# A change to a kernel

A Trainium2 kernel in raw Bass. Each change is traced through the code before it is run; then its result is given, and at the end why.

## The inputs

From the reference program:

~~~python
D_MODEL = 1024
BATCH = 1
SEQ = 256
DEPTH = 2
N_MIXERS = 2
HEAD_DIM = 64
N_HEADS = D_MODEL // HEAD_DIM
N_RWKV = (DEPTH + 1) // 2
N_MOBA = DEPTH // 2
DECAY_LORA = max(32, int(round(1.8 * D_MODEL ** 0.5 / 32)) * 32)
AAA_LORA = max(32, int(round(1.8 * D_MODEL ** 0.5 / 32)) * 32)
GATE_LORA = max(32, int(round(0.6 * D_MODEL ** 0.8 / 32)) * 32)
GN_EPS = HEAD_DIM * 1e-5
MOBA_BLOCK = 256
MOBA_TOPK = 3
Q_CHUNK = 128
ROPE_THETA = 10000.0
D_FF = -(-8 * D_MODEL // (3 * 256)) * 256
ALPHA = (2 * DEPTH) ** 0.25
BETA = (8 * DEPTH) ** -0.25
LN_EPS = 1e-5
DEPTH_2 = 1
N_MEM = 256
CONV_CH = D_MODEL
CONV_WIDTH = 31
N_HEADS_2 = 8
HEAD_DIM_2 = D_MODEL // N_HEADS_2
ATTN_W = N_HEADS_2 * HEAD_DIM_2
IDX_HEADS = 8
IDX_DIM = 64
TOPK_MAX = 256
Q_BLOCK = 128
X_HEADS = 4
X_HEAD_DIM = 128
X_W = X_HEADS * X_HEAD_DIM
D_FF_2 = 4 * D_MODEL
EPS = 1e-6
IN_SIZES = (CONV_CH, CONV_CH, ATTN_W, ATTN_W, ATTN_W, IDX_HEADS * IDX_DIM, IDX_DIM, IDX_HEADS, D_MODEL, D_MODEL)
def setup_inputs(seed=0):
    out = dict(first_inputs(seed))
    for name, value in second_inputs(seed + 1).items():
        if name != "x":
            out[name + "_2"] = value
    return out
def setup_inputs(seed=0):
    import zlib
    import numpy as np
    out = dict(_drawn_inputs(seed))
    spreads = {}
    factors = {'rwkv_w1': 5.401,
     'rwkv_w2': 5.311,
     'rwkv_a0': 4.056,
     'rwkv_k_k': 5.147,
     'rwkv_k_a': 3.688,
     'rwkv_gn_g': 3.933,
     'rwkv_gn_b': 6.626,
     'norm_mix_g_2': 3.373,
     'b_gate_2': 8.0,
     'conv_b_2': 3.853,
     'conv_ln_g_2': 7.099,
     'conv_ln_b_2': 7.965,
     'norm_x_g_2': 8.0,
     'norm_mem_g_2': 8.0,
     'norm_ffn_g_2': 9.617,
     'norm_final_g_2': 8.093}
    for name, (base, spread) in spreads.items():
        noise = np.random.default_rng([zlib.crc32(name.encode()), seed]).standard_normal(out[name].shape)
        drawn = base * np.exp(spread * noise) if base else spread * noise
        out[name] = __import__('jax').numpy.asarray(drawn.astype(out[name].dtype))
    for name, factor in factors.items():
        out[name] = (out[name] * factor).astype(out[name].dtype)
    return out
~~~

## The kernel

This version passes the check below. Parts that the changes do not touch are left out, as marked.

~~~python
from contextlib import ExitStack
import numpy as np
import concourse.bass as bass
from concourse import mybir
F32 = mybir.dt.float32
F32R = mybir.dt.float32r
ALU = mybir.AluOpType
ACT = mybir.ActivationFunctionType
AX = mybir.AxisListType.X
C = 1024
T = 256
KT = 8
# ... lines 13 to 49 left out
    same = (p // 64) == (f // 64)
# ... lines 51 to 66 left out
        self.engine, self.sem, self.n = engine, sem, 0
# ... lines 68 to 115 left out
def build(nc, a, out):
    ctx = ExitStack()
    with ctx:
# ... lines 119 to 121 left out
        Hb = ctx.enter_context(nc.sbuf_tensor("Hb", [128, 2048], F32))
        with nc.sbuf_tensor("SL", [128, 2048], F32R) as SL, nc.sbuf_tensor("XH", [128, 2048], F32R) as XH:
# ... lines 124 to 127 left out
        VX = ctx.enter_context(nc.sbuf_tensor("VX", [128, 2, 512], F32))
        ST = ctx.enter_context(nc.sbuf_tensor("ST", [128, 512], F32))
        HV = ctx.enter_context(nc.sbuf_tensor("HV", [128, 32], F32))
        with nc.sbuf_tensor("PA", [128, NPA], F32) as PA:
# ... lines 132 to 137 left out
        with nc.sbuf_tensor("PF", [128, 2048], F32) as PF, nc.sbuf_tensor("HH", [128, 2, 512], F32R) as HH, \
                nc.sbuf_tensor("HL", [128, 2, 512], F32R) as HL:
            pass
        with nc.sbuf_tensor("PK", [128, 6384], F32), nc.sbuf_tensor("KL", [128, 2048], F32R) as KL:
            pass
        PH = ctx.enter_context(nc.sbuf_tensor("PH", [128, NPA - NLOW], F32))
        PS = [ctx.enter_context(nc.psum_tensor(f"PS{i}", [128, 512], F32)) for i in range(8)]
        def sem(n):
            return ctx.enter_context(nc.semaphore(n))
# ... lines 147 to 155 left out
        s_kq, s_nm, s_nr, s_rs_, s_gr, s_gk = (sem(n) for n in ("k_sq", "k_norm_mm", "k_norm", "r_out", "r_decayed", "k_decayed"))
        s_ks, s_yp, s_bm, s_bv = (sem(n) for n in ("k_scaled", "rk_out", "bonus_mm", "bonus_out"))
# ... lines 158 to 160 left out
        s_rh, s_rr, s_sv, s_sa, s_st, s_ss = (sem(n) for n in ("rhs_mm", "rhs", "solve_mm", "solved", "state_mm", "state"))
        s_ou, s_yy, s_zero = sem("y_mm"), sem("y_out"), sem("zeroed")
# ... lines 163 to 211 left out
        VV = take(2048).rearrange("p (t c) -> p t c", t=2)
        YY = take(2048).rearrange("p (t c) -> p t c", t=2)
        SG = take(512).rearrange("p (m t) -> p m t", m=2)
        AR = take(4096).rearrange("p (m c s t) -> p m c s t", m=8, c=2, s=2)
        BE = take(2048).rearrange("p (m t) -> p m t", m=8)
        KA = take(2048).rearrange("p (m t) -> p m t", m=8)
        DX = take(8)
        take = area(PA, 0)
        BV = PA[:, NLOW - 2048:NLOW].rearrange("p (t c) -> p t c", t=2)
        XX = take(2048).rearrange("p (k t) -> p k t", k=8)
        XM = [take(2048).rearrange("p (k t) -> p k t", k=8) for _ in range(2)]
        P2 = take(2048)
        TW = take(256)
        TA = take(256)
        cs = take(516).rearrange("p (a t) -> p a t", t=129)
        sg, aa0, aa1, qq, kS1 = (take(512) for _ in range(5))
        kS0, rS0, kk0 = (PA[:, 12288 + 512 * n:12800 + 512 * n] for n in range(3))
        take = area(PA, NLOW + 2048)
        EE2 = [take(516).rearrange("p (a t) -> p a t", t=129) for _ in range(2)]
        EI0 = take(512)
        take = area(PA, NLOW + 12808)
        EI1, rS1 = take(512), take(512)
        EI2, kS2, rS2, kk2 = (EI0, EI1), (kS0, kS1), (rS0, rS1), (kk0, PA[:, 0:512])
        RN, POW = ST[:, 192:200], ST[:, 184:192]
        NS = [[Xb[:, 0:432], Xb[:, 432:864], Xb[:, 864:1232], Xb[:, 1232:1664], Hb[:, 0:496]],
              [PA[:, 8192 + o:8192 + o + n] for o, n in ((0, 432), (432, 432), (864, 368), (1232, 432), (1664, 496))]]
        TD = [Hb[:, 512:1024], PA[:, 10368:10880]]
        DB = [v3(Hb[:, 1024:1280], 16), v3(PA[:, 10880:11136], 16)]
        PR = [Hb[:, 1280:1536], PA[:, 11136:11392]]
        XC = [v3(Hb[:, 1792:2048], 16), v3(PA[:, 11392:11648], 16)]
        ROWS = [(14, 13, 12, 11, 10, 9), (8, 7, 6), (5, 4), (3, 2), (1, 0)]
        MEM = PA[:, NPA - 2048:NPA].rearrange("p (t c) -> p t c", t=2)
        MT = PA[:, NPA - 4096:NPA - 2048].rearrange("p (k t) -> p k t", k=8)
        MSQ = PA[:, NPA - 4096:NPA - 2048].rearrange("p (t c) -> p t c", t=2)
        MEM_OUT = [KX[:, u, :] for u in range(4)] + [VX[:, u % 2, 256 * (u // 2):256 * (u // 2) + 256] for u in range(4)]
        MEM_AT = [PS[5][:, 0:256], PS[4][:, 0:256]] * 4
        w2v, a2v = P2[0:64, 0:1024], P2[64:128, 0:1024]
        mid, nmid, em = ST[:, 32:36], ST[:, 36:40], ST[:, 40:44]
        take = area(PA, 0)
        AT = take(8192).rearrange("p (i s t) -> p i s t", i=16, s=4)
# ... lines 252 to 258 stand in the diff
        Xi = Hb[:, :].rearrange("p (g n) -> p g n", g=4)
        XZ = Sb[:, :].rearrange("p (g a n) -> p g a n", g=4, a=2)
        Xq, Zq = XZ[:, :, 0, :], XZ[:, :, 1, :]
        Wq = Xb[:, 0:1024].rearrange("p (g n) -> p g n", g=4)
        i4 = ident.unsqueeze(1).broadcast_to([128, 4, 128])
        m16 = cst('m16').unsqueeze(1).broadcast_to([128, 4, 128])
        blk = cst('blk').rearrange("p (b r) -> p b r", b=4).unsqueeze(1).broadcast_to([128, 2, 4, 16])
        eye16 = cst('eye16').unsqueeze(1).broadcast_to([128, 16, 16])
        def row_at(r):
            b = [r in rows for rows in ROWS].index(True)
            o = sum(16 * (16 - q) for q in ROWS[b] if q > r)
            return b, o, o + 16 * (16 - r)
        def lvl(l):
            off = CST['lvl'][0] + 64 * (l - 4)
            return CB[:, off:off + 64].unsqueeze(1).broadcast_to([128, 4, 64])
# ... lines 274 to 285 stand in the diff
        take = area(PH, 0)
        QQ = take(2048).rearrange("p (k t) -> p k t", k=8)
        KK = take(2048).rearrange("p (k t) -> p k t", k=8)
        V2 = take(2048).rearrange("p (t c) -> p t c", t=2)
        OT = take(2048).rearrange("p (k t) -> p k t", k=8)
        raw = [take(512) for _ in range(2)]
        rc = [take(512) for _ in range(2)]
        TMP = take(3072)
        OTf = OT.rearrange("p k t -> p (k t)")
        cosb = cst('cos').unsqueeze(1).broadcast_to([128, 2, 256])
        sinb = cst('sin').unsqueeze(1).broadcast_to([128, 2, 256])
        take = area(PH, 0)
        UB = take(8 * 286).rearrange("p (k t) -> p k t", k=8)
        CV = take(2048).rearrange("p (k t) -> p k t", k=8)
        Q3 = take(2048).rearrange("p (k t) -> p k t", k=8)
        K3 = take(2048).rearrange("p (k t) -> p k t", k=8)
        V3 = take(2048).rearrange("p (t c) -> p t c", t=2)
        GC = take(2048).rearrange("p (k t) -> p k t", k=8)
        GA = take(2048).rearrange("p (k t) -> p k t", k=8)
        TM3 = take(3072)
        WI = take(16)
        SC = take(384)
        sgb = [TM3[:, i * 512:(i + 1) * 512] for i in range(2)]
        QI = TM3[:, 1024:2048].rearrange("p (k t) -> p k t", k=4)
        KI = TM3[:, 2048:2304]
        RL = [TM3[:, 2304:2688], TM3[:, 2688:3072]]
        CVf = CV.rearrange("p k t -> p (k t)")
        cmean, crst, SQC = K3[:, 0, :], K3[:, 1, :], Q3.rearrange("p k t -> p (k t)")
        AO, MX = (XH, SL), (XH, KL)
        sp = [(0, 128), (128, 384)]
        def hp(h):
            return slice(64 * (h % 2), 64 * (h % 2) + 64)
        class Att:
# ... lines 319 to 334 left out
        A3 = Att(24, 4, lambda h: Q3[:, h, :], lambda h: KX[:, h, :], lambda h, s: VX[:, s, h * 128:h * 128 + 128],
                 lambda h: (slice(0, 128), Q3[:, h, :], True), 1, 128 ** -0.5, False, TM3, (0, 1, 2, 3, 4, 5), None)
        OUTS = {0: 0, 16: 8, 24: 16}
        def wcols(M, c0, n, k0=0, kn=8):
            src = M[k0 * 128:(k0 + kn) * 128, c0:c0 + n].rearrange("(k p) n -> p k n", p=128)
            return (lambda r: r[:, 0:kn * n].rearrange("p (k n) -> p k n", k=kn)), src
        def sync_program(d):
# ... lines 342 to 346 left out
            def gains(name, g_, b_):
                piece(name, (lambda r: r[:, 0:1024], g_.broadcast_to([128, 1024])),
                      (lambda r: r[:, 1024:2048], b_.broadcast_to([128, 1024])))
            def ffn(f, n, units, w_in, w_down):
                for j in range(n + 1):
                    if j < n:
                        for u, un in enumerate(units):
                            piece(f'f{f}{un}{j}', wcols(w_in, u * 256 * n + 256 * j, 256))
                        if j == 1 and f < 2:
                            if f == 0:
                                d.wait_ge(s_yy, 8)
                            else:
                                d.wait_ge(s_pv, 16)
                            for g_, h in ((a['lnmg'], 0), (a['lnmb'], 1)):
                                d.dma_start(GB[:, 1024 * h:1024 * h + 1024], g_[f:f + 1, :].broadcast_to([128, 1024])).then_inc(s_gb, 16)
# ... lines 362 to 442 left out
            piece('nfin', (lambda r: r[:, 0:1024], a['nfin'].broadcast_to([128, 1024])))
# ... lines 444 to 453 left out
        def act_k(k, two=None):
            h, l = two or (AH, AL)
            return h[:, k * 256:k * 256 + 256], l[:, k * 256:k * 256 + 256]
        def act_kt(k, tt, two=None):
# ... lines 458 to 460 left out
        def wsl(name, n, k, c0, c1):
            s = W[name] % NW
            return v3(WH[s], n)[:, k, c0:c1], v3(WL[s], n)[:, k, c0:c1]
        def tensor_program(e):
# ... lines 465 to 527 left out
            def memory_turn(kps):
                e.wait_ge(s_nv, 1)
                e.wait_ge(s_na, 1)
                e.wait_ge(s_yy, 4)
                for kp in kps:
                    if kp >= 2:
                        e.wait_ge(s_mte, kp - 1)
                    for m in range(2):
                        for tt in range(2):
                            k = 2 * kp + m
                            o_ = PS[2 + kp % 2][:, (2 * m + tt) * 128:(2 * m + tt + 1) * 128]
                            t = e.transpose(o_, MEM[:, tt, k * 128:(k + 1) * 128], ident)
# ... lines 540 to 546 left out
            def to_chan(name, src, banks, between=None):
                for tt in range(2):
# ... lines 549 to 558 left out
                    for k in range(8):
                        o_ = PS[banks[k // 2]][:, (2 * (k % 2) + tt) * 128:(2 * (k % 2) + tt + 1) * 128]
                        t = e.transpose(o_, src[:, tt, k * 128:(k + 1) * 128], ident)
# ... lines 562 to 583 left out
            def down(f, n, j, tt, mem_units):
# ... lines 585 to 589 left out
                for h in range(2):
                    for m in range(2):
                        c0 = m * 256 + tt * 128
                        hh = HH[:, j % 2, c0:c0 + 128], HL[:, j % 2, c0:c0 + 128]
# ... lines 594 to 678 left out
            for m, (c0, c1) in enumerate([(0, 128), (128, 160)]):
                for k in range(8):
                    if m == 0:
                        mixed(2, k)
                    t = e.matmul(PS[7 - 4 * m][0:c1 - c0, 0:256], wv[:, k, c0:c1], XM[0][:, k, :], start=k == 0, stop=k == 7)
# ... lines 684 to 697 left out
            def decay(j):
# ... lines 699 to 704 left out
                for m in range(2):
                    c0 = (2 * j + m) * 128
                    e.matmul(PS[4][:, m * 256:m * 256 + 256], w2v[:, c0:c0 + 128], TW[0:64, :], start=True, stop=True)
                    t = e.matmul(PS[5][:, m * 256:m * 256 + 256], a2v[:, c0:c0 + 128], TA[64:128, :], start=True, stop=True)
                t.then_inc(s_dz, 1)
            def bonus(j):
                e.wait_ge(s_yp, j + 1)
                if j:
                    e.wait_ge(s_bv, j)
# ... lines 714 to 718 left out
            def form(half, g, banks):
                for n in range(4):
                    c, h, m, pp = prob(half, g, n)
                    b = banks[n % len(banks)]
                    at = 16 * half + 4 * g + n
                    rhs = AR[pp, m, c, :, :].rearrange("p s t -> p (s t)")
                    if n >= len(banks) or (half == 0 and g):
                        e.wait_ge(s_at, at - len(banks) + 1)
                    e.matmul(PS[b][:, 0:256], BE[pp, m, c * 128:c * 128 + 128], rhs, start=True, stop=True)
                    e.matmul(PS[b][:, 256:512], KA[pp, m, c * 128:c * 128 + 128], rhs, start=True, stop=True).then_inc(s_fm, 1)
# ... lines 729 to 740 left out
            def block_form(half, pair):
# ... lines 742 to 744 left out
                for n in range(4):
                    for t in range(2):
                        c, h, m, pp = prob(half, pair + 2 * t, n)
                        o_ = 256 * t + 128 * (n // 2)
                        x = e.matmul(PS[2 + n % 2][:, o_:o_ + 128], BE[pp, m, c * 128:c * 128 + 128], AR[pp, m, c, 0, :],
# ... lines 750 to 764 left out
            def block_turn(half, g, b):
                e.wait_ge(s_zb, 4 * half + g + 1)
                for n in range(4):
                    ns = slice(n * 64, n * 64 + 64)
                    for q in (slice(0, 64), slice(64, 128)):
                        t = e.matmul(PS[b][q, ns], Zq[q, g, ns], ident[q, q], start=True, stop=True)
                t.then_inc(s_zt, 1)
            decay(0)
            for j in range(4):
                for n, (name, i, slot) in enumerate(((f'k{j}', 4, 0), (f'r{j}', 5, 1))):
                    e.wait_ge(*landed(name))
                    if j:
                        e.wait_ge(*((s_kq, j), (s_rs_, j))[n])
# ... lines 778 to 807 left out
            def invert_w(half, l, g):
# ... lines 809 to 817 left out
                    e.wait_ge(s_xz, at - 3)
                if g >= 2:
                    e.wait_ge(s_wt, at - 1)
                for n in range(4):
                    ns = slice(n * 64, n * 64 + 64)
                    o_ = PS[g % 2][:, ns]
                    if l < 6:
                        for q in (slice(0, 64), slice(64, 128)):
                            t = e.matmul(o_[q, :], AT[q, 4 * g + n, 0, q], Zq[q, g, ns], start=True, stop=True)
                    else:
                        t = e.matmul(o_[64:128, :], AT[0:64, 4 * g + n, 0, 64:128], Zq[0:64, g, ns], start=True, stop=True)
                t.then_inc(s_iw, 1)
            def invert_xz(half, l, g):
                bank = PS[4 + g]
                at = 12 * half + 4 * (l - 4) + g
                e.wait_ge(s_wt, at + 1)
                if l == 4:
                    e.wait_ge(s_xb, 8 if half else g + 1)
                    if half == 0 and g == 2:
                        e.wait_ge(s_bv, 4)
                for n in range(4):
                    ns = slice(n * 64, n * 64 + 64)
                    if l < 6:
                        for q in (slice(0, 64), slice(64, 128)):
                            t = e.matmul(bank[q, ns], Wq[q, g, ns], Xq[q, g, ns], start=True, stop=True)
                    else:
                        t = e.matmul(bank[0:64, ns], Wq[64:128, g, ns], Xi[64:128, g, n * 128 + 64:n * 128 + 128], start=True, stop=True)
                if l < 6:
                    for n in range(4):
                        ns, zs = slice(n * 64, n * 64 + 64), slice(256 + n * 64, 320 + n * 64)
                        for q in (slice(0, 64), slice(64, 128))[0:6 - l]:
                            t = e.matmul(bank[q, zs], Xq[q, g, ns], Wq[q, g, ns], start=True, stop=True)
                t.then_inc(s_ix, 1)
# ... lines 851 to 868 stand in the diff
                for m in range(4):
                    for e_ in range(2):
                        h = 8 * half + 2 * m + e_
                        g, n = (h % 8) // 4, h % 4
                        pp = slice(64 * e_, 64 * e_ + 64)
                        e.matmul(PS[6][pp, m * 64:m * 64 + 64], KTt[:, m, pp], VV[:, 0, h * 64:h * 64 + 64], start=True, stop=False)
                        t = e.matmul(PS[6][pp, m * 64:m * 64 + 64], BT[:, m, pp], SA[:, g, n * 64:n * 64 + 64], start=False, stop=True)
                t.then_inc(s_st, 1)
            def outputs(half, c, parts=(0, 1)):
                for gg in parts:
                    g, b = 2 * c + gg, 2 + gg
                    if c == 1:
                        e.wait_ge(s_sa, 4 * half + g + 1)
                        e.wait_ge(s_rr, 4 * half + g + 1)
# ... lines 883 to 895 stand in the diff
                    b = (4, 5, 0, 1)[2 * tt + h]
                    e.matmul(PS[b][:, :], SG[:, 0, tt * 128:tt * 128 + 128], ring('g2')[:, h * 512:h * 512 + 512], start=True, stop=False)
                    e.matmul(PS[b][:, :], SG[0:32, 1, tt * 128:tt * 128 + 128], ring('g2')[0:32, 1024 + h * 512:1536 + h * 512],
                             start=False, stop=True).then_inc(s_gt, 1)
            e.wait_ge(*landed('g2'))
            e.wait_ge(s_dt, 4)
            gates(0)
            norm_spread(3)
            e.wait_ge(s_kq, 4)
            e.wait_ge(s_rs_, 4)
            gates(1)
            e.wait_ge(s_sn, 5)
            e.wait_ge(s_gta, 2)
            for g in range(4):
                block_turn(0, g, 2 + g)
            e.wait_ge(s_gta, 4)
            e.wait_ge(s_gk, 2)
            e.wait_ge(s_xb, 2)
            for g in range(4):
                form(0, g, [0, 1, 2, 3])
            bonus(3)
            e.wait_ge(s_gk, 4)
            e.wait_ge(s_xb, 4)
            turned(0, [4, 5])
            def turn_y(part):
                for tt in range(2):
                    e.wait_ge(s_yn, 2 * part + tt + 1)
                    for k in range(4 * part, 4 * part + 4):
                        o_ = PS[k // 2][:, (2 * (k % 2) + tt) * 128:(2 * (k % 2) + tt + 1) * 128]
                        t = e.transpose(o_, YY[:, tt, k * 128:(k + 1) * 128], ident)
                        if tt and k % 2:
                            t.then_inc(s_tr, 1)
            for half in range(2):
# ... lines 929 to 958 left out
                if half == 0:
                    e.wait_ge(s_sa, 2)
                    form(1, 0, [0, 1, 5])
                e.wait_ge(s_ss, half + 1)
                e.wait_ge(s_yy, 4 * half + 2)
# ... lines 964 to 982 left out
                e.wait_ge(s_yy, 3)
# ... lines 984 to 992 left out
            e.wait_ge(s_yy, 8)
# ... lines 994 to 1206 left out
            def cross_values(i):
# ... lines 1208 to 1211 left out
                e.matmul(PS[b][:, 0:256], VX[:, 0, i * 128:i * 128 + 128], pt[:, 0:256], start=True, stop=False)
                e.matmul(PS[b][:, 0:256], VX[:, 1, i * 128:i * 128 + 128], pt[:, 256:512], start=False, stop=True).then_inc(s_pv, 1)
# ... lines 1214 to 1242 left out
        def scalar_program(s):
            own_act = Own(s, s_ao)
            hi_n = 0
            def ahead(name, n=2):
                nonlocal hi_n
                while hi_n < len(SPLIT) and RING.index(SPLIT[hi_n]) <= RING.index(name) + n:
# ... lines 1249 to 1251 left out
                    s.activation(WH[hi_n % NW], ring(SPLIT[hi_n]), ACT.Copy, bias=0.0, scale=1.0).then_inc(s_hi, 1)
# ... lines 1253 to 1255 left out
            def y_out(part):
                s.wait_ge(s_tr, 2 * part + 1)
                for m in range(2):
                    t = s.activation(XT[:, 4 * part + m, :], PS[2 * part][:, m * 256:(m + 1) * 256], ACT.Copy, bias=0.0, scale=1.0)
                t.then_inc(s_tca, 1)
                for c in (2 * part, 2 * part + 1):
                    s.wait_ge(s_tcv if c % 2 else s_tca, part + 1)
                    sl = slice(c * 512, c * 512 + 512)
                    s.activation(AH[:, sl], Xb[:, sl], ACT.Copy, bias=0.0, scale=1.0).then_inc(s_th, 1)
            def chan_out(name, dst, banks):
                n = CHAN.index(name)
                g_, b_ = GAINS[name]
                for kp in range(5):
                    if kp in (0, 2):
                        s.wait_ge(s_tr, 4 * n + kp + 1)
                        for m in range(2):
                            k = 2 * kp + m
                            pv = PS[banks[kp]][:, m * 256:(m + 1) * 256]
                            if g_ is None:
                                t = s.activation(dst[:, k, :], pv, ACT.Copy, bias=0.0, scale=1.0)
# ... lines 1276 to 1278 left out
                    if kp:
# ... lines 1280 to 1282 left out
                        s.activation(AH[:, sl], Xb[:, sl], ACT.Copy, bias=0.0, scale=1.0).then_inc(s_th, 1)
            def rounded(src, chunks, scale=1.0, into=AH):
                for c in chunks:
                    sl = slice(c * 512, c * 512 + 512)
                    s.activation(into[:, sl], src[:, sl], ACT.Copy, bias=0.0, scale=scale).then_inc(s_th, 1)
            def sqrt_table():
                s.activation(ST[:, 4:5], cst('ones')[:, 0:1], ACT.Sqrt, bias=0.0, scale=1.0)
            def square(tt, h):
                sl = slice(h * 512, h * 512 + 512)
                o_ = ST[:, 2 * tt + h:2 * tt + h + 1]
                s.activation(S1[:, tt, sl], H[:, tt, sl], ACT.Square, bias=0.0, scale=1.0, accum_out=o_).then_inc(s_sq, 1)
# ... lines 1294 to 1296 left out
            def mem_out(u):
                s.wait_ge(s_mkv, u + 1)
                s.activation(MEM_OUT[u], MEM_AT[u], ACT.Copy, bias=0.0, scale=1.0).then_inc(s_mkvo, 1)
# ... lines 1300 to 1312 left out
            def small(dst, name, banks):
                piece_done(name)
                for m, b in enumerate(banks):
                    t = s.activation(dst[:, 256 * m:256 * m + 256], PS[b][:, 256:512], ACT.Copy, bias=0.0, scale=1.0)
                t.then_inc(s_fc, 1)
            def ffn(f, gated):
                n, at = FFN_N[f], FFN_AT[f]
                for j in range(n + 1):
                    if j < n:
# ... lines 1322 to 1342 left out
                        s.activation(HH[:, j % 2, :], HTf[:, j % 2, :], ACT.Copy, bias=0.0, scale=1.0).then_inc(s_fhh, 1)
                    if j >= 1:
                        ahead(f'f{f}d{j - 1}', 1 if j == n else 2)
            def turned_heads(A, i):
                at = A.at
                if 2 <= i < A.nh + 2:
                    h = i - 2
                    s.wait_ge(s_pt, at + h + 1)
                    s.activation(A.PT[:, h % 2, 0:A.W], PS[A.banks[2 + h % 2]][:, 0:A.W], ACT.Copy, bias=0.0, scale=1.0).then_inc(s_pta, 1)
                if i >= 3:
                    h = i - 3
                    _, dst, last = A.outp(h)
                    if last:
                        s.wait_ge(s_pv, at + h + 1)
                        s.activation(dst, PS[A.banks[4 + (h // A.od) % 2]][:, 0:256], ACT.Copy, bias=0.0, scale=1.0).then_inc(s_oa, 1)
# ... lines 1358 to 1375 left out
            s.activation(TA[64:128, :], PS[6][64:128, 0:256], ACT.Copy, bias=0.0, scale=1.0).then_inc(s_low, 1)
# ... lines 1377 to 1381 left out
            for h in range(2):
                for tt in range(2):
                    s.wait_ge(s_vp, 4 * h + tt + 3)
                    s.activation(VV[:, tt, h * 512:h * 512 + 512], PS[(0, 1, 2, 4)[2 * h + tt]][:, :], ACT.Copy, bias=0.0, scale=1.0).then_inc(s_vv, 1)
# ... lines 1386 to 1398 left out
            def exps(j):
                s.wait_ge(s_mid, j + 1)
                if j >= 2:
                    s.wait_ge(s_yp, j - 1)
                    s.wait_ge(s_gk, j - 1)
# ... lines 1404 to 1408 left out
            def rows_out(half, b):
                n = sum(16 * (16 - r) for r in ROWS[b])
                s.wait_ge(s_se, 5 * half + b + 1)
                s.activation(NS[half][b], PS[2 + b % 2][:, 0:n], ACT.Copy, bias=0.0, scale=1.0).then_inc(s_sn, 1)
            def block_turned(half, g, b):
                s.wait_ge(s_zt, 4 * half + g + 1)
                s.activation(Xq[:, g, :], PS[b][:, 0:256], ACT.Copy, bias=0.0, scale=1.0).then_inc(s_xb, 1)
            decay(0)
            exps(0)
            for j in range(4):
                kS, kk, rS = kS2[j % 2], kk2[j % 2], rS2[j % 2]
                s.wait_ge(s_kr, 2 * j + 1)
                s.activation(kS, PS[0][:, :], ACT.Copy, bias=0.0, scale=1.0)
                for m in range(2):
                    sl = slice(m * 256, m * 256 + 256)
                    t = s.activation(kk[:, sl], PS[0][:, sl], ACT.Copy, bias=0.0, scale=vec('k_k', 2 * j + m))
                own_act(t)
                own_act.done()
                if j:
                    s.wait_ge(s_nb, j)
                s.activation(qq, kk, ACT.Square, bias=0.0, scale=1.0).then_inc(s_kq, 1)
                if j < 3:
                    decay(j + 1)
                    exps(j + 1)
                else:
                    for b in range(4):
                        rows_out(0, b)
                s.wait_ge(s_nr, j + 1)
                s.activation(v3(qq, 64), RN.unsqueeze(2).broadcast_to([128, 8, 64]), ACT.Copy, bias=0.0, scale=1.0).then_inc(s_nq, 1)
                s.wait_ge(s_kr, 2 * j + 2)
                if j >= 2:
                    s.wait_ge(s_bm, j - 1)
                s.activation(rS, PS[1][:, :], ACT.Copy, bias=0.0, scale=1.0).then_inc(s_rs_, 1)
            rows_out(0, 4)
            def turned(half):
                for n, dst in enumerate((BT, KTt)):
                    s.wait_ge(s_tu, 2 * half + n + 1)
                    s.activation(dst.rearrange("p m n -> p (m n)"), PS[n if half else 4 + n][:, :], ACT.Copy, bias=0.0, scale=1.0).then_inc(s_tua, 1)
            def inverted(half, l, g):
                s.wait_ge(s_ix, 12 * half + 4 * (l - 4) + g + 1)
                bank = PS[4 + g]
                if l == 6:
                    t = s.activation(v3(Xi[0:64, g, :], 128)[:, :, 64:128], v3(bank[0:64, 0:256], 64), ACT.Copy, bias=0.0, scale=1.0)
                elif l == 5:
                    s.activation(Zq[0:64, g, :], bank[0:64, 256:512], ACT.Copy, bias=0.0, scale=1.0)
                    for q in (slice(0, 64), slice(64, 128)):
                        t = s.activation(v3(Xi[q, g, :], 128)[:, :, q], v3(bank[q, 0:256], 64), ACT.Copy, bias=0.0, scale=1.0)
                else:
                    t = s.activation(XZ[:, g, :, :].rearrange("p a n -> p (a n)"), bank[:, :], ACT.Copy, bias=0.0, scale=1.0)
# ... lines 1458 to 1478 stand in the diff
            def gn_sqrt(n, c, half):
                va_ = ST[:, 136 + 16 * (2 * c + half):144 + 16 * (2 * c + half)]
                s.wait_ge(s_g3, n)
                s.activation(va_, va_, ACT.Sqrt, bias=0.0, scale=1.0).then_inc(s_g4, 1)
            s.wait_ge(s_bm, 3)
            s.wait_ge(s_gk, 3)
            for tt in range(2):
                for h in range(2):
                    s.wait_ge(s_gt, 2 * tt + h + 1)
                    s.activation(GT_[:, tt, h * 512:h * 512 + 512], PS[(4, 5, 0, 1)[2 * tt + h]][:, :], ACT.Copy, bias=0.0, scale=1.0).then_inc(s_gta, 1)
            for g in range(4):
                block_turned(0, g, 2 + g)
            turned(0)
            lower = Xi[64:128, :, :].rearrange("p g (n c) -> p (g n) c", n=4)[:, :, 0:64]
            s.activation(lower, cst('ones')[64:128, 0:64].unsqueeze(1).broadcast_to([64, 16, 64]), ACT.Copy, bias=0.0, scale=0.0)
            s.wait_ge(s_mem, 16)
            for tt in range(2):
                for h in range(2):
                    sl = slice(h * 512, h * 512 + 512)
                    s.activation(MSQ[:, tt, sl], MEM[:, tt, sl], ACT.Square, bias=0.0, scale=1.0,
                                 accum_out=ST[:, 2 * tt + h:2 * tt + h + 1]).then_inc(s_sq, 1)
            def memory_turned(kps):
                for kp in kps:
                    s.wait_ge(s_mt, kp + 1)
                    for m in range(2):
                        t = s.activation(MT[:, 2 * kp + m, :], PS[2 + kp % 2][:, m * 256:(m + 1) * 256], ACT.Copy,
                                         bias=0.0, scale=vec('nmem', 2 * kp + m))
                    t.then_inc(s_mte, 1)
            for half in range(2):
                for l in range(4, 7):
                    if (half, l) == (0, 5):
                        s.wait_ge(s_rv, 1)
# ... lines 1511 to 1524 left out
                    if (half, l) == (0, 6):
# ... lines 1526 to 1528 left out
                        s.activation(MEM[:, 1, :], MEM[:, 1, :], ACT.Copy, bias=0.0, scale=ST[:, 61:62]).then_inc(s_na, 1)
# ... lines 1530 to 1572 left out
            def rope_raw(u, name):
# ... lines 1574 to 1576 left out
                s.activation(raw[u % 2], PS[4 + u % 4][:, :], ACT.Copy, bias=0.0, scale=1.0).then_inc(s_rw, 1)
            def moba_v(h, banks, name, half_mm):
                for tt in range(2):
                    s.wait_ge(s_ho, half_mm) if tt == 0 else piece_done(name)
                    s.activation(V2[:, tt, h * 512:h * 512 + 512], PS[banks[tt]][:, :], ACT.Copy, bias=0.0, scale=1.0).then_inc(s_v2, 1)
# ... lines 1582 to 1653 left out
            def chan_to(dst, j, name, b):
                piece_done(name)
                s.activation(dst[:, 2 * j:2 * j + 2, :].rearrange("p m t -> p (m t)"), PS[b][:, :], ACT.Copy, bias=0.0, scale=1.0).then_inc(s_q2, 1)
            def dsa_v(h, banks, name, half_mm):
                for tt in range(2):
                    s.wait_ge(s_ho, half_mm) if tt == 0 else piece_done(name)
                    s.activation(V3[:, tt, h * 512:h * 512 + 512], PS[banks[tt]][:, :], ACT.Copy, bias=0.0, scale=1.0).then_inc(s_q2, 1)
# ... lines 1661 to 1667 left out
            s.activation(KI, PS[2][:, 0:256], ACT.Copy, bias=0.0, scale=1.0)
            s.activation(WI.rearrange("p (t n) -> p t n", t=2), v3(PS[2][:, 256:512], 128)[:, :, 120:128], ACT.Copy,
# ... lines 1670 to 1742 left out
            def cross_q(j):
                piece_done(f'xq{j}')
                for m in range(2):
                    t = s.activation(Q3[:, 2 * j + m, :], PS[(6, 4)[m] if j == 0 else 7][:, 256 * m:256 * m + 256], ACT.Copy, bias=0.0, scale=1.0)
# ... lines 1747 to 1755 left out
            def cross_turned(i):
# ... lines 1757 to 1759 left out
                s.activation(A3.PT[:, i % 2, :], PS[2 + i % 2][:, :], ACT.Copy, bias=0.0, scale=1.0).then_inc(s_pta, 1)
            def cross_out(i):
                s.wait_ge(s_pv, 25 + i)
                s.activation(Q3[:, i, :], PS[4 + i % 2][:, 0:256], ACT.Copy, bias=0.0, scale=1.0).then_inc(s_oa, 1)
# ... lines 1764 to 1798 left out
        def vector_program(v):
# ... lines 1800 to 2018 left out
            def decay(j):
# ... lines 2020 to 2025 left out
                else:
                    v.wait_ge(s_zero, 1)
# ... lines 2028 to 2034 left out
            def bonus(j):
# ... lines 2036 to 2039 left out
                per_head = PS[7][:, 0:8].rearrange("p (t h) -> p t h", t=2).unsqueeze(3).broadcast_to([128, 2, 4, 64])
                v.tensor_tensor(heads_(BV), per_head, heads_(VV), ALU.mult).then_inc(s_bv, 1)
            def formed(half, g, banks):
                for n in range(4):
                    v.wait_ge(s_fm, 16 * half + 4 * g + n + 1)
                    v.tensor_tensor(AT[:, 4 * g + n, :, :].rearrange("p s t -> p (s t)"), PS[banks[n % len(banks)]][:, :], cst('atm'), ALU.mult).then_inc(s_at, 1)
                if half:
                    unit(half, g)
            def unit(half, g):
                a_ = AT[:, 4 * g:4 * g + 4, 0, :]
                v.wait_ge(s_at, 16 * half + 4 * g + 4)
                v.tensor_tensor(a_, a_, i4, ALU.add).then_inc(s_ad, 1)
            def carried(j):
                EE = EE2[j % 2]
                v.wait_ge(s_ee, j + 1)
                for m in range(2):
                    v.tensor_tensor(DX[:, 2 * j + m:2 * j + m + 1], EE[:, 2 * m, 128:129], em[:, 2 * m + 1:2 * m + 2], ALU.mult)
            def keys(j):
# ... lines 2058 to 2062 left out
                ARa = AR[:, 2 * j:2 * j + 2, :, 0, :].rearrange("p m c t -> p (m c) t")
# ... lines 2064 to 2080 left out
            def gate_bonus(c):
                gn = ring('gn')
                if c == 0:
                    v.wait_ge(*landed('gn'))
                    v.wait_ge(s_gta, 4)
                    v.wait_ge(s_bv, 4)
# ... lines 2087 to 2113 left out
            def block_wide(half, g):
                own_dve.done()
                for e_ in range(2):
                    o = 8 * (g % 2) + 4 * e_ + 2 * (g // 2)
                    z = Zq[:, g, :].rearrange("p (u e b r) -> p u e b r", u=2, e=2, b=4)[:, :, e_, :, :]
                    xc = XC[half][:, o:o + 2, :].unsqueeze(2).broadcast_to([128, 2, 4, 16])
                    t = v.tensor_tensor(z, xc, blk, ALU.mult)
                t.then_inc(s_zb, 1)
            decay(0)
            for j in range(4):
                carried(j)
                if j >= 2:
                    block(0, 2 * j - 4)
                    block(0, 2 * j - 3)
                if j:
                    keys(j - 1)
                if j >= 2:
                    bonus(j - 2)
                if j < 3:
                    decay(j + 1)
                v.wait_ge(s_nm, j + 1)
                own_dve.done()
                v.tensor_scalar(RN, PS[6][:, 0:8], 1e-24, None, ALU.max).then_inc(s_nx, 1)
            block_inverse(0)
            for g in range(4):
                block_wide(0, g)
            bonus(2)
            keys(3)
            for g in range(4):
                formed(0, g, [0, 1, 2, 3])
                unit(0, g)
            bonus(3)
            def inverse_w(half, l, g):
                v.wait_ge(s_iw, 12 * half + 4 * (l - 4) + g + 1)
                bank = PS[g % 2][:, 0:256]
                if l < 6:
                    t = v.tensor_tensor(v3(Wq[:, g, :], 64), v3(bank, 64), lvl(l), ALU.mult)
                else:
                    t = v.tensor_copy(Wq[64:128, g, :], bank[64:128, :])
# ... lines 2153 to 2163 stand in the diff
                Y3 = v3(Y, 64)
                o_ = 128 + 16 * (2 * c + half)
                mu_, va_ = ST[:, o_:o_ + 8], ST[:, o_ + 8:o_ + 16]
                if step == 0:
                    v.wait_ge(s_yy, 4 * half + 2 * c + 2)
                    own_dve(v.tensor_reduce(mu_, Y3, AX, ALU.add))
                if step == 1:
                    own_dve.done()
                    own_dve(v.tensor_scalar(mu_, mu_, 1.0 / 64, None, ALU.mult))
                    own_dve.done()
                    v.tensor_tensor(Y3, Y3, mu_.unsqueeze(2).broadcast_to([128, 8, 64]), ALU.subtract).then_inc(s_g1, 1)
                if step == 3:
                    v.wait_ge(s_g2, n)
                    own_dve(v.tensor_reduce(va_, v3(SQ, 64), AX, ALU.add))
                    own_dve.done()
                    v.tensor_scalar(va_, va_, 1.0 / 64, GN_EPS, ALU.mult, ALU.add).then_inc(s_g3, 1)
                if step == 5:
                    v.wait_ge(s_g4, n)
                    own_dve(v.reciprocal(va_, va_))
                    own_dve.done()
                    own_dve(v.tensor_tensor(Y3, Y3, va_.unsqueeze(2).broadcast_to([128, 8, 64]), ALU.mult))
                if step == 6:
                    v.wait_ge(s_gtg, c + 1)
                    own_dve.done()
                    own_dve(v.tensor_tensor(Y, Y, GT_[:, c, half * 512:half * 512 + 512], ALU.mult))
                if step == 7:
                    own_dve.done()
                    v.tensor_tensor(Y, Y, BV[:, c, half * 512:half * 512 + 512], ALU.add).then_inc(s_yn, 1)
            for half in range(2):
                for l in range(4, 7):
                    for g in range(4):
                        inverse_w(half, l, g)
# ... lines 2196 to 2397 left out
            for c in range(2):
                cv = CV[:, 4 * c:4 * c + 4, :]
                v.tensor_tensor(cv, cv, cmean.unsqueeze(1).broadcast_to([128, 4, 256]), ALU.subtract).then_inc(s_cc, 1)
# ... lines 2401 to 2407 left out
            for c in range(2):
                cv = CV[:, 4 * c:4 * c + 4, :]
                v.tensor_tensor(cv, cv, crst.unsqueeze(1).broadcast_to([128, 4, 256]), ALU.mult).then_inc(s_cn, 1)
# ... lines 2411 to 2465 left out
            remainder('xo', Q3.rearrange("p k t -> p (k t)"), range(2))
            ahead('xo0')
            v.wait_ge(s_ho, 11)
            add_h(0, 0, XO)
            v.wait_ge(s_ho, 12)
            add_h(0, 1, XO)
            rms_scaled(3, 0)
            piece_done('xo0')
            add_h(1, 0, XO)
            piece_done('xo1')
            add_h(1, 1, XO)
            rms_scaled(3, 1)
            chan_out('nffn', XT, [0, 1, 2, 3])
            ffn(2, False)
            for n in range(4):
                if n == 3:
                    piece_done('f2d15')
                else:
                    v.wait_ge(s_dn, 7 + n)
                add_h(n // 2, n % 2)
                if n % 2:
                    final(n // 2)
        def gpsimd_program(g):
            own_pool = Own(g, s_go)
            own_pool(g.memset(POW, -0.5))
            g.memset(cs[:, :, 0:1], 0.0).then_inc(s_zero, 1)
            for j in range(4):
                ARr = AR[:, 2 * j:2 * j + 2, :, 1, :].rearrange("p m c t -> p (m c) t")
                g.wait_ge(s_nx, j + 1)
                own_pool.done()
                g.tensor_tensor(RN, RN, POW, ALU.pow).then_inc(s_nr, 1)
                g.wait_ge(s_rs_, j + 1)
# ... lines 2498 to 2507 stand in the diff
                    g.wait_ge(*landed('ln1'))
                else:
                    g.wait_ge(s_gb, 16 * (q + 2))
                g.wait_ge(s_ly, 2 * q + 2)
                g.wait_ge(s_lx, q + 1)
                for tt in range(2):
                    g.wait_ge(s_lo, W['mv1s'] + 1 + tt if q == 1 else W[f'f{q // 2}d1'] + 1 + 4 * tt)
                    own_pool(g.tensor_tensor(H[:, tt, :], S1[:, tt, :], gains[:, 0:1024], ALU.mult))
                    if q != 1:
                        g.wait_ge(s_lo, W[f'f{q // 2}d1'] + 3 + 4 * tt)
                    own_pool.done()
                    t = g.tensor_tensor(H[:, tt, :], H[:, tt, :], gains[:, 1024:2048], ALU.add)
                t.then_inc(s_lh, 1)
            h_out(0)
            h_out(1)
            for u in range(8):
                g.wait_ge(s_rw, u + 1)
                if u >= 2:
                    g.wait_ge(s_rp, u - 1)
                g.tensor_tensor(rc[u % 2].rearrange("p (m t) -> p m t", m=2), raw[u % 2].rearrange("p (m t) -> p m t", m=2),
                                cosb, ALU.mult).then_inc(s_rc, 1)
            h_out(2)
            gains = ring('ln3')
            g.wait_ge(*landed('ln3'))
            g.wait_ge(s_ly, 7)
            for h in range(2):
                sl = slice(h * 512, h * 512 + 512)
                own_pool(g.tensor_tensor(H[:, 0, sl], S1[:, 0, sl], gains[:, sl], ALU.mult))
                own_pool.done()
                g.tensor_tensor(H[:, 0, sl], H[:, 0, sl], gains[:, 1024 + h * 512:1536 + h * 512], ALU.add).then_inc(s_h3g, 1)
            g.memset(UB[:, :, 0:30], 0.0).then_inc(s_pad, 1)
        block = ctx.enter_context(nc.Block())
# ... lines 2540 to 2597 left out
~~~

## The check

Each version is built for the chip and then run in the instruction-level simulator with its race detector on. The run must end, and the outputs must be finite and agree with the reference within bounds. A version can fail by a data race, a semaphore race, a deadlock, NaN or inf, wrong values, a read of memory that it has not written, or a refusal by the build. The simulator fills memory that was never written with NaN and refuses most reads of bytes that still belong to an earlier tile. The race detector takes semaphore waits and drains, with what follows from them, as order. Queue order serves between TensorE's matmuls and transposes, except in the row-tile case below; on another engine it does not order a compute instruction's write after an earlier compute instruction's read, whatever the distance. It also counts as data races, when nothing orders them, two engines on one PSUM bank and 32-partition quadrant, reads included; two matmuls from different row tiles of one tiling mode into one bank and quadrant; and two Pool instructions in which different Q7 cores both read or both write the same 16 partitions, the cores being counted from each operand's start partition. A wait on an engine's compute instruction covers its earlier compute instructions. Most reads of SBUF or PSUM bytes last written under another tensor's name are refused, padding included.

## Change 1, to the kernel above

~~~diff
--- before.py
+++ after.py
@@ -252,7 +252,7 @@
         BT = KX[:, 0:2, :].rearrange("p a t -> p (a t)").rearrange("p (m n) -> p m n", m=4)
         KTt = KX[:, 2:4, :].rearrange("p a t -> p (a t)").rearrange("p (m n) -> p m n", m=4)
         RR = VX[:, 0, :].rearrange("p (g n) -> p g n", g=2)
-        SS = VX[:, 1, :].rearrange("p (m e n) -> p m e n", m=4, e=2)
+        SS = VX[:, 1, 0:256].rearrange("p (m n) -> p m n", m=4)
         SA = PA[:, NLOW + 12808:NLOW + 13832].rearrange("p (g n) -> p g n", g=4)
         GT_ = PA[:, 12288:14336].rearrange("p (t c) -> p t c", t=2)
         SQ = AR[:, 0, :, :, :].rearrange("p c s t -> p (c s t)")
@@ -274,12 +274,6 @@
         def prob(half, g, n):
             h = 8 * half + 4 * (g % 2) + n
             return g // 2, h, h // 2, slice(64 * (h % 2), 64 * (h % 2) + 64)
-        def own(ap):
-            q = ap.rearrange("p (q e x) -> p q e x", q=2, e=2)
-            return [q[:, :, e_, 64 * e_:64 * e_ + 64] for e_ in range(2)]
-        def by_head(ap):
-            q = ap.rearrange("p (q e x) -> p q e x", q=2, e=2)
-            return [q[:, :, e_, :] for e_ in range(2)]
         GTf = v3(PF[:, 0:1024], 512)
         HTf = v3(PF[:, 1024:2048], 512)
         GB = PH[:, 4096:6144]
@@ -851,18 +845,16 @@
             def rhs_of(half, g):
                 for n in range(4):
                     c, h, m, pp = prob(half, g, n)
-                    ns = slice(n * 128, n * 128 + 128)
-                    t = e.matmul(PS[g][:, ns], AT[:, 4 * g + n, 2, :], VV[:, c, m * 128:m * 128 + 128], start=True, stop=c == 0)
+                    ns = slice(n * 64, n * 64 + 64)
+                    t = e.matmul(PS[g][:, ns], AT[:, 4 * g + n, 2, :], VV[:, c, h * 64:h * 64 + 64], start=True, stop=c == 0)
                     if c == 1:
-                        t = e.matmul(PS[g][:, ns], AR[:, m, 1, 0, :], SS[:, m - 4 * half, :, :].rearrange("p e n -> p (e n)"),
-                                     start=False, stop=True)
+                        t = e.matmul(PS[g][:, ns], AR[pp, m, 1, 0, :], SS[pp, m - 4 * half, :], start=False, stop=True)
                 t.then_inc(s_rh, 1)
             def solve(half, g):
                 e.wait_ge(s_rr, 4 * half + g + 1)
                 for n in range(4):
-                    q = 128 * (n // 2)
-                    t = e.matmul(PS[4 + g][:, n * 128:n * 128 + 128], Xi[:, g, n * 128:n * 128 + 128], RR[:, g % 2, q:q + 128],
-                                 start=True, stop=True)
+                    ns = slice(n * 64, n * 64 + 64)
+                    t = e.matmul(PS[4 + g][:, ns], Xi[:, g, n * 128:n * 128 + 128], RR[:, g % 2, ns], start=True, stop=True)
                 t.then_inc(s_sv, 1)
             def state(half):
                 e.wait_ge(s_sa, 4 * half + 2)
@@ -883,13 +875,11 @@
                     for n in range(4):
                         _, h, m, pp = prob(half, g, n)
                         i = 4 * g + n
-                        ns = slice(n * 128, n * 128 + 128)
-                        q = 128 * (n // 2)
-                        e.matmul(PS[b][:, ns], AT[:, i, 3, :], VV[:, c, m * 128:m * 128 + 128], start=True, stop=False)
-                        t = e.matmul(PS[b][:, ns], AT[:, i, 1, :], SA[:, g, q:q + 128], start=False, stop=c == 0)
+                        ns = slice(n * 64, n * 64 + 64)
+                        e.matmul(PS[b][:, ns], AT[:, i, 3, :], VV[:, c, h * 64:h * 64 + 64], start=True, stop=False)
+                        t = e.matmul(PS[b][:, ns], AT[:, i, 1, :], SA[:, g, ns], start=False, stop=c == 0)
                         if c == 1:
-                            t = e.matmul(PS[b][:, ns], AR[:, m, 1, 1, :], SS[:, m - 4 * half, :, :].rearrange("p e n -> p (e n)"),
-                                         start=False, stop=True)
+                            t = e.matmul(PS[b][:, ns], AR[pp, m, 1, 1, :], SS[pp, m - 4 * half, :], start=False, stop=True)
                     t.then_inc(s_ou, 1)
             def gates(tt):
                 for h in range(2):
@@ -1458,21 +1448,15 @@
                 t.then_inc(s_xz, 1)
             def rhs_out(half, g):
                 s.wait_ge(s_rh, 4 * half + g + 1)
-                for o_, i_ in zip(by_head(RR[:, g % 2, :]), own(PS[g][:, :])):
-                    t = s.activation(o_, i_, ACT.Copy, bias=0.0, scale=1.0)
-                t.then_inc(s_rr, 1)
+                s.activation(RR[:, g % 2, :], PS[g][:, 0:256], ACT.Copy, bias=0.0, scale=1.0).then_inc(s_rr, 1)
             def solved(half, g):
                 s.wait_ge(s_sv, 4 * half + g + 1)
-                for o_, i_ in zip(by_head(SA[:, g, :]), own(PS[4 + g][:, :])):
-                    t = s.activation(o_, i_, ACT.Copy, bias=0.0, scale=1.0)
-                t.then_inc(s_sa, 1)
+                s.activation(SA[:, g, :], PS[4 + g][:, 0:256], ACT.Copy, bias=0.0, scale=1.0).then_inc(s_sa, 1)
             def outputs(half, c):
                 for gg in range(2):
                     s.wait_ge(s_ou, 4 * half + 2 * c + gg + 1)
                     c0 = half * 512 + gg * 256
-                    for o_, i_ in zip(by_head(YY[:, c, c0:c0 + 256]), own(PS[2 + gg][:, :])):
-                        t = s.activation(o_, i_, ACT.Copy, bias=0.0, scale=1.0)
-                    t.then_inc(s_yy, 1)
+                    s.activation(YY[:, c, c0:c0 + 256], PS[2 + gg][:, 0:256], ACT.Copy, bias=0.0, scale=1.0).then_inc(s_yy, 1)
             def gn_square(n, c, half):
                 s.wait_ge(s_g1, n)
                 s.activation(SQ, YY[:, c, half * 512:half * 512 + 512], ACT.Square, bias=0.0, scale=1.0).then_inc(s_g2, 1)
@@ -2153,11 +2137,8 @@
                 t.then_inc(s_wt, 1)
             def state(half):
                 v.wait_ge(s_st, half + 1)
-                v.wait_ge(s_zero, 2)
-                for m in range(4):
-                    for e_ in range(2):
-                        pp = slice(64 * e_, 64 * e_ + 64)
-                        t = v.tensor_scalar(SS[pp, m, e_, :], PS[6][pp, m * 64:m * 64 + 64], DX[pp, 4 * half + m:4 * half + m + 1], None, ALU.mult)
+                t = v.tensor_tensor(SS, PS[6][:, 0:256].rearrange("p (m n) -> p m n", m=4),
+                                    DX[:, 4 * half:4 * half + 4].unsqueeze(2).broadcast_to([128, 4, 64]), ALU.mult)
                 t.then_inc(s_ss, 1)
             def group_norm(n, c, half, step):
                 Y = YY[:, c, half * 512:half * 512 + 512]
@@ -2498,10 +2479,6 @@
                 g.tensor_tensor(ARr, v3(rS2[j % 2], 128), EE2[j % 2][:, :, 1:129], ALU.mult).then_inc(s_gr, 1)
                 g.wait_ge(s_ks, j + 1)
                 g.tensor_tensor(KA[:, 2 * j:2 * j + 2, :].rearrange("p m t -> p (m t)"), kS2[j % 2], EI2[j % 2], ALU.mult).then_inc(s_gk, 1)
-            g.wait_ge(s_gk, 4)
-            g.wait_ge(s_bv, 4)
-            g.wait_ge(s_rs_, 4)
-            g.memset(SS, 0.0).then_inc(s_zero, 1)
             def h_out(q):
                 gains = ring('ln1') if q == 1 else GB
                 if q == 1:
~~~

### Trace

1. Hunks in order.
- `SS`: from all 512 columns of `VX[:, 1, :]` as (m, e, n) to columns 0:256 as (m, n).
- `own` and `by_head` are deleted.
- `rhs_of`: per-head width 128 becomes 64 in `PS[g]`; the state term goes from K=128 to K=64 on `pp`. `solve`: width 64 in `PS[4 + g]`.
- Tensor `outputs`: width 64 in `PS[2 + gg]`; the state term is again K=64 on `pp`.
- Scalar `rhs_out`, `solved`, `outputs`: one contiguous 256-column copy each, with increments of `s_rr`, `s_sa`, `s_yy` unchanged in number.
- Vector `state`: one `tensor_tensor` replaces eight `tensor_scalar`; `wait_ge(s_zero, 2)` goes.
- Pool: three waits and the `memset(SS, 0.0)` with its `s_zero` increment go.

2. Layout through the solve. `prob` gives h = 8·half + 4·(g%2) + n, m = h // 2, c = g // 2. For half 0, g=2: heads 0,1,2,3, m = 0,0,1,1, `pp` = 0:64, 64:128, 0:64, 64:128. `VV[:, c, h * 64:h * 64 + 64]` is exactly that head. `rhs_of` puts head n at columns 64n; `rhs_out` copies 0:256 straight into `RR[:, g % 2, :]`. `solve` reads `RR[:, g % 2, ns]` with ns = 64n. The old path placed the same values there through q, e with n = 2q + e. For the last case, half 1, g=3: h = 12..15, m = 6,6,7,7, `m - 4 * half` = 2,2,3,3, inside the four rows of `SS`. Indices agree.

3. Layout through state and outputs. `SA[:, g, n * 64:n * 64 + 64]` in the tensor `state` is unchanged and matches `solved`. `YY[:, c, c0:c0 + 256]` with c0 = 512·half + 256·gg holds heads 8·half + 4·gg + n, which is h. `PS[6][pp, m*64...]` holds the state of head 2m+e on its own 64 partitions, so `SS[pp, m, :]` holds that head's state. The old code multiplied a block-diagonal `SS` and kept the diagonal blocks; the new one computes only those blocks. The arithmetic is equal.

4. Operand legality of the vector `state`. Inputs are `PS[6]` and `DX` broadcast along the last dimension, the output is SBUF, all of shape [128, 4, 64]. One tensor input lies in PSUM, which is the permitted number. `DX[:, 4 * half:4 * half + 4]` is the column that the old scalar pointer named. Vector wrote `DX` in `carried(0..3)` long before. Later Vector increments, such as those of `s_at` and `s_wt`, feed TensorE's work before `s_st`, so the wait on `s_st` covers those writes.

5. Removed memset. Is a byte of `SS` read unwritten? `SS` is now 256 columns on 128 partitions, and `v.tensor_tensor(SS, ...)` writes all of them. The readers wait on `e.wait_ge(s_ss, half + 1)`. No read reaches columns 256:512 through `SS`; the later reads of `VX[:, 1, ...]` take what `MEM_OUT` or other code writes. The other printed wait on `s_zero` asks for 1, met by `g.memset(cs[:, :, 0:1], 0.0)`. Of the three removed Pool waits, `s_bv` and `s_gk` are covered for Vector's write of `SS`: the tensor `invert_xz` waits for `s_bv` 4 before half 0 proceeds, and TensorE waits for `s_gk` 4 before `turned`. No starvation follows.

6. Rewriting `SS` in half 1 needs the half 0 reads finished. `s_st` at 2 comes from a TensorE instruction issued after the half 0 outputs as far as the printed structure shows; the loop lines are left out, and the change does not move them.

7. PSUM accumulation. For n=0 in `rhs_of` with c=1: a K=128 matmul with start=True, then the K=64 one with start=False on the same 64 columns. For n=1 the start clears the bank's written bits, but group 0 is already closed and only its data are kept. The bits of columns 64:128 are set by the first matmul, and the second adds. The values are sound if the writes land in order.

8. Do they have an order? `e.matmul(PS[g][:, ns], AR[pp, m, 1, 0, :], SS[pp, m - 4 * half, :], ...)`. The row tile comes from the start partition of the operands, as the Trainium skill's TensorE page says. For half 0, g=2: n=0 uses rows 0-63 and writes `PS[2][:, 0:64]`; n=1 uses rows 64-127 and writes `PS[2][:, 64:128]`. `AR[pp, m, 1, 0, :]` has 128 columns, so each writes all 128 partitions, hence all four quadrants. Both are 64-row, 128-column tiles, one tiling mode, two row tiles, one bank. n=2 returns to rows 0-63 and n=3 to rows 64-127. No semaphore wait stands between n=0 and n=3. The Trainium skill's PSUM page states that different row tiles may not access one bank at the same time, that software must synchronise them, and that such writes raise the collision error or give wrong sums even at disjoint columns.

9. Does the K=128 matmul between them order the pair? Between n=0's and n=1's state terms stands the full-array `AT[:, 4 * g + n, 2, :]` matmul. It is of another tiling mode, so queue order stands between it and each neighbour, and a chain through it is conceivable. The check, however, names the pair itself: two matmuls from different row tiles of one mode in one bank and quadrant, for which queue order does not serve, with only semaphore waits and drains as order. No wait or drain is present. The Trainium skill does not say that an intervening full-array matmul serves as that synchronisation, so this step leaves some doubt.

10. How other places arrange the same thing. `form` gives n=0 and n=1 separate banks, and with three banks n=3 reaches bank 0 only after a wait on `s_at`. `block_form` uses `PS[2 + n % 2]`, so each bank sees one row tile. `decay` puts rows 0:64 in `PS[4]` and rows 64:128 in `PS[5]`. `invert_w` with two `q` writes disjoint partition halves. The old `rhs_of` and `outputs` used all 128 rows with a zero-padded `SS`, so no row tile arose. The new lines alone put both row tiles over the same quadrants of a bank with no wait.

11. Tensor `outputs`, c=1, half 0, gg=0: `PS[2]` takes `AR[pp, m, 1, 1, :]` with `SS[pp, ...]` for n=0 (rows 0-63) and n=1 (rows 64-127), with two K=128 matmuls between. The same pattern appears in `PS[3]` for gg=1 and again in half 1. `solve` keeps K=128 and is clean.

12. Weighing. Layout, arithmetic, semaphore counts and initialisation close. What remains is the pair of row tiles in one bank and quadrant, present on every schedule, first met in `rhs_of(0, 2)` on `PS[2]` and repeated in `outputs`. The only thing that could save it is a chain of order through the full-array matmul between. The forecast is a data race reported on the PSUM bank.

Verdict before the run: it fails with a data race (chance of passing: 20 in 100).

### Result

The version failed with a data race.

~~~text
PsumBankConflict: PSUM bank conflict (core 0): PE WRITE(PS2) and the earlier PE WRITE(PS2) both use PSUM bank 2, partitions 0-31, and nothing orders them: the earlier instruction is PE instruction #664 and engine PE is only synchronized with PE instructions through #656. PSUM collision: two Tensor Engine matmuls from different row tiles (stationary operands at SBUF partitions 0 and 64, tiling mode 64x128) write the same PSUM bank quadrant (partitions 0-127 and 0-127) without ordering. The PE array runs different row tiles of one tiling mode concurrently; on trn2 this is NRT error 1004 (PSUM_COLLISION) at 4 or more fp32 columns per matmul and silently wrong sums at 1-2 columns.
Prior Instruction I-5425 :  PE Matmult out=[dt.float32@PS2_set:[[512, 128], [1, 64]]] in=[dt.float32@VX_set+512:[[1024, 64], [1, 64]], dt.float32@PA_set+21248:[[34432, 64], [1, 128]]] start_tensor_calc=False stop_tensor_calc=True tile_size=(64, 128) tile_position=(0, 0) 
Current Instruction I-5427 :  PE Matmult out=[dt.float32@PS2_set+64:[[512, 128], [1, 64]]] in=[dt.float32@VX_set+66048:[[1024, 64], [1, 64]], dt.float32@PA_set+2224896:[[34432, 64], [1, 128]]] start_tensor_calc=False stop_tensor_calc=True tile_size=(64, 128) tile_position=(64, 0) 
~~~

## Trying a fix

Step 8 found it, and step 11 the copies in `outputs`. The two writes, `PS2_set` and `PS2_set+64` at tile positions (0, 0) and (64, 0), are its n=0 and n=1 state terms; PE is synchronized only through #656, short of #664. Each bank needs a completion wait between row tiles.

~~~diff
--- before.py
+++ after.py
@@ -161,4 +161,5 @@
         s_rh, s_rr, s_sv, s_sa, s_st, s_ss = (sem(n) for n in ("rhs_mm", "rhs", "solve_mm", "solved", "state_mm", "state"))
         s_ou, s_yy, s_zero = sem("y_mm"), sem("y_out"), sem("zeroed")
+        s_rowt = sem("row_tiles")
         s_g1, s_g2, s_g3, s_g4, s_yn = (sem(n) for n in ("gn_centred", "gn_sq", "gn_var", "gn_std", "y_normed"))
         s_sq, s_rv, s_rsd, s_rr_, s_nv, s_na = (sem(n) for n in ("rms_sq", "rms_var", "rms_std", "rms_rstd", "rms_out0", "rms_out1"))
@@ -457,4 +458,5 @@
             return v3(WH[s], n)[:, k, c0:c1], v3(WL[s], n)[:, k, c0:c1]
         def tensor_program(e):
+            own_rows = Own(e, s_rowt)
             def split_ready(name):
                 e.wait_ge(s_lo, W[name] + 1)
@@ -844,10 +846,14 @@
                 t.then_inc(s_ix, 1)
             def rhs_of(half, g):
-                for n in range(4):
+                for n in (0, 2, 1, 3):
                     c, h, m, pp = prob(half, g, n)
+                    if c == 1 and n == 1:
+                        own_rows.done()
                     ns = slice(n * 64, n * 64 + 64)
                     t = e.matmul(PS[g][:, ns], AT[:, 4 * g + n, 2, :], VV[:, c, h * 64:h * 64 + 64], start=True, stop=c == 0)
                     if c == 1:
                         t = e.matmul(PS[g][:, ns], AR[pp, m, 1, 0, :], SS[pp, m - 4 * half, :], start=False, stop=True)
+                        if n == 2:
+                            own_rows(t)
                 t.then_inc(s_rh, 1)
             def solve(half, g):
@@ -873,6 +879,8 @@
                         e.wait_ge(s_sa, 4 * half + g + 1)
                         e.wait_ge(s_rr, 4 * half + g + 1)
-                    for n in range(4):
+                    for n in (0, 2, 1, 3):
                         _, h, m, pp = prob(half, g, n)
+                        if c == 1 and n == 1:
+                            own_rows.done()
                         i = 4 * g + n
                         ns = slice(n * 64, n * 64 + 64)
@@ -881,4 +889,6 @@
                         if c == 1:
                             t = e.matmul(PS[b][:, ns], AR[pp, m, 1, 1, :], SS[pp, m - 4 * half, :], start=False, stop=True)
+                            if n == 2:
+                                own_rows(t)
                     t.then_inc(s_ou, 1)
             def gates(tt):
~~~

The order 0, 2, 1, 3 issues both rows 0-63 terms, then waits for the n=2 term before any rows 64-127 term. Each accumulation group still closes before the next start, and n=3 stays last, carrying `s_rh` or `s_ou`. A later call reuses the bank only after its reader. The risks are the left-out body of `Own`, one more semaphore, and a fault hidden behind the first, such as a left-out user of `s_zero`. Chance of passing: 85 in 100.

The patched version passed the check.

The run confirms that one completion wait per group, with heads in the order 0, 2, 1, 3, orders the row tiles in `rhs_of` and tensor `outputs`; the patched version was not run on a chip. It cures the fault and keeps the change whole. The forecast's "A later call reuses the bank only after its reader" rests partly on left-out call sites. Neither function's hunk was tested alone.

## Why change 1 failed

Two row tiles of one tiling mode may not write one bank and quadrant without a wait or a drain between them. The rule comes from the check's description, the message and the Trainium skill's PSUM page. Before the change, both state terms contracted all 128 rows against the zero-padded `SS`, so no row tile arose.

The skill page measured error 1004 at 4 or more columns, and here there are 64. Whether a full-array matmul in between prevents the overlap on a chip stays unclear; it was not run there.

The trace in hindsight. Step 8 decided it. One phrase there credits the PSUM page with more than it states: that row-tile writes fail "even at disjoint columns". The page speaks of disjoint columns for two different engines; for row tiles it gives error 1004 at 4 or more columns and wrong sums at 1-2. The disjoint case for row tiles comes from this message.

Step 9's doubt is settled for the checker: the full-array matmul between the pair does not order the pair. Step 6 rested on left-out lines. Step 5 guessed at later writers of `VX` and left the removed `s_rs_` wait unexamined.

To carry over. When a matmul's contraction is narrowed from 128 rows to per-head halves, list the row tile, bank and output partitions of neighbouring matmuls. Two row tiles of one mode on one bank and quadrant need a semaphore wait or a drain between them, even at disjoint columns and with a full-array matmul in between, for this checker.
